# A change to a kernel

A Trainium2 kernel in Tile. Each change is traced through the code before it is run; then its result is given, and at the end why.

## The inputs

From the reference program:

~~~python
D_MODEL = 1024
BATCH = 1
SEQ = 1024
DEPTH = 1
HEAD_DIM = 64
HEADS_PER_GROUP = 8
DILATED_GROUPS = ((128, 1), (512, 4), (2048, 16))
N_GROUPS = len(DILATED_GROUPS)
N_ATTN_HEADS = N_GROUPS * HEADS_PER_GROUP
ATTN_W = N_ATTN_HEADS * HEAD_DIM
ATTN_OUT_W = HEADS_PER_GROUP * HEAD_DIM
BLOCK = 128
REL_BUCKETS = 32
REL_MAX_DISTANCE = 2048
CONV_CHANNELS = D_MODEL
CONV_WIDTH = 31
FFN_HIDDEN = -(-8 * D_MODEL // (3 * 256)) * 256
IN_W = 3 * ATTN_W + 2 * CONV_CHANNELS + 2 * D_MODEL
RMS_EPS = 1e-6
LN_EPS = 1e-5
NEG_INF = -1e30
kernel_name = "hybrid_dilated_attn_conformer_conv_gated_block"
_drawn_inputs = setup_inputs
def setup_inputs(seed: int = 0) -> dict:
    key = jax.random.key(seed)
    ks = jax.random.split(key, 20)
    f32 = jnp.float32
    def nrm(k, shape, scale):
        return jax.random.normal(k, shape, f32) * scale
    def gain(k, shape):
        return 1.0 + 0.05 * jax.random.normal(k, shape, f32)
    return {
        "x": jax.random.normal(ks[0], (BATCH, SEQ, D_MODEL), f32),
        "rel_bias_table": nrm(ks[1], (REL_BUCKETS, N_ATTN_HEADS), 0.2),
        "g_pre_mix": gain(ks[2], (DEPTH, D_MODEL)),
        "w_in": nrm(ks[3], (DEPTH, D_MODEL, IN_W), D_MODEL ** -0.5),
        "b_glu": nrm(ks[4], (DEPTH, 2 * CONV_CHANNELS), 0.02),
        "w_dw": nrm(ks[5], (DEPTH, CONV_WIDTH, CONV_CHANNELS), CONV_WIDTH ** -0.5),
        "b_dw": nrm(ks[6], (DEPTH, CONV_CHANNELS), 0.02),
        "g_conv_ln": gain(ks[7], (DEPTH, CONV_CHANNELS)),
        "b_conv_ln": nrm(ks[8], (DEPTH, CONV_CHANNELS), 0.02),
        "w_conv_out": nrm(ks[9], (DEPTH, CONV_CHANNELS, D_MODEL), CONV_CHANNELS ** -0.5),
        "b_conv_out": nrm(ks[10], (DEPTH, D_MODEL), 0.02),
        "w_attn_out": nrm(ks[11], (DEPTH, ATTN_OUT_W, D_MODEL), ATTN_OUT_W ** -0.5),
        "w_mix_out": nrm(ks[12], (DEPTH, D_MODEL, D_MODEL), D_MODEL ** -0.5),
        "g_post_mix": gain(ks[13], (DEPTH, D_MODEL)),
        "g_pre_ffn": gain(ks[14], (DEPTH, D_MODEL)),
        "w_ffn_in": nrm(ks[15], (DEPTH, D_MODEL, 2 * FFN_HIDDEN), D_MODEL ** -0.5),
        "w_ffn_out": nrm(ks[16], (DEPTH, FFN_HIDDEN, D_MODEL), FFN_HIDDEN ** -0.5),
        "g_post_ffn": gain(ks[17], (DEPTH, D_MODEL)),
    }
def setup_inputs(seed=0):
    import zlib
    import numpy as np
    out = dict(_drawn_inputs(seed))
    spreads = {}
    factors = {'b_glu': 3.046, 'b_conv_ln': 3.637}
    for name, (base, spread) in spreads.items():
        noise = np.random.default_rng([zlib.crc32(name.encode()), seed]).standard_normal(out[name].shape)
        drawn = base * np.exp(spread * noise) if base else spread * noise
        out[name] = __import__('jax').numpy.asarray(drawn.astype(out[name].dtype))
    for name, factor in factors.items():
        out[name] = (out[name] * factor).astype(out[name].dtype)
    return out
~~~

## The kernel

This version passes the check below. Parts that the changes do not touch are left out, as marked.

~~~python
from contextlib import ExitStack
from collections import deque
import math
import concourse.bass as bass
import concourse.tile as tile
from concourse import mybir
from concourse._compat import with_exitstack
F32 = mybir.dt.float32
F32R = mybir.dt.float32r
F16 = mybir.dt.float16
BF16 = mybir.dt.bfloat16
I32 = mybir.dt.int32
AF = mybir.ActivationFunctionType
OP = mybir.AluOpType
AX = mybir.AxisListType
T = 1024
D = 1024
KT = 8
H = 512
FF = 2816
FT = FF // 128
# ... lines 22 to 26 left out
ROOT = 1 / 32
# ... lines 28 to 31 left out
TINY, W_TOP, H_TOP, A_TOP = 2.0 ** -60, 2.0 ** -13, 256.0, 2.0 ** -13
# ... lines 33 to 36 left out
PLAIN = 2
# ... lines 38 to 45 left out
def f(ap):
    return ap if ap.dtype == F16 else ap.bitcast(F32)
class Build:
    def __init__(self, ctx, tc, aps):
        self.tc, self.nc = tc, tc.nc
        self.__dict__.update(aps)
        self.small = ctx.enter_context(tc.tile_pool(name="small", bufs=1))
# ... lines 53 to 59 left out
        self.jobs, self.sent, self.queued = [], 0, 0
        self.f16, self.pre, self.planned, self.scale, self.peak = set(), set(), set(), {}, {}
        self.wsplit = self.nc.vector
    def slot(self, dt=F32, shape=None):
        self.uid += 1
        return self.pool.tile(shape or [128, 1024], dt, tag="b", bufs=NSLOT, name=f"b{self.uid}")
# ... lines 66 to 68 left out
    def half(self, dt=F32, shape=None):
        self.uid += 1
        return self.pool.tile(shape or [128, 512], dt, tag="c", bufs=NHALF, name=f"c{self.uid}")
# ... lines 72 to 79 left out
    def bank(self, tag="g"):
        self.uid += 1
        return self.psum.tile([128, 512], F32, tag=tag, bufs=self.tags[tag], name=f"p{self.uid}")
    def tiny(self, n, tag, bufs, dt=F32):
        self.uid += 1
        return self.small.tile([128, n], dt, tag=tag, bufs=bufs, name=f"{tag}{self.uid}")
    def power(self, dst, src):
        self.nc.vector.tensor_scalar(dst.bitcast(I32), src.bitcast(I32), 0x7F800000, None, op0=OP.bitwise_and)
    def peaks(self, i):
        nc = self.nc
        m = self.tiny(2, "pk", 4)
# ... lines 91 to 97 stand in the diff
        if n == 2:
            self.nc.scalar.activation(p, m[:, 0:1], AF.Identity, bias=m[:, 1:2])
        else:
            self.nc.scalar.copy(p, m[:, 0:1])
        return p
    def bound(self, a, p):
        nc = self.nc
        ps = self.bank(self.stag)
        nc.tensor.matmul(ps[:, 0:1], self.ones16, p, start=True, stop=True)
# ... lines 107 to 112 stand in the diff
        a, w, u = t[:, 0:1], t[:, 1:2], t[:, 2:5]
        self.bound(a, self.peak.pop(i))
        nc.vector.reciprocal(w, a)
        nc.vector.tensor_scalar(u, self.unscale[i >= self.fi0], a, None, op0=OP.mult)
# ... lines 117 to 122 stand in the diff
    def input_scales(self):
        nc = self.nc
# ... lines 125 to 139 stand in the diff
            g = self.small.tile([128, 8], F32, name=f"hg{e}")
            nc.vector.tensor_scalar(g, self.col8(c), t[:, 1:2], None, op0=OP.mult)
            self.gain.append(g)
            self.unscale.append(t[:, 2:5])
            self.top.append(t[:, 1:2])
    def early_scales(self, groups):
        nc = self.nc
        m = self.small.tile([128, 24], F32, name="em")
        t = self.small.tile([128, 5], F32, name="cs")
        self.conv_bias = self.small.tile([128, 8], F32, name="cb")
        for c, x, k in ((0, C_GLN, 32), (1, C_BLN, 1)):
            nc.scalar.activation(self.junk[:, :8], self.col8(x), AF.Square, scale=k * A_TOP, accum_out=m[:, c:c + 1])
        pa = self.total(m[:, 0:2], 2)
        yield 6
        self.bound(t[:, 0:1], pa)
        nc.vector.reciprocal(t[:, 1:2], t[:, 0:1])
        yield 2
        todo = [(e, j) for e, jobs in enumerate(groups) for j in jobs]
        x, ends = None, {len(jobs) + 2 + sum(len(y) for y in groups[:e]): e for e, jobs in enumerate(groups)}
        for n in range(2, len(todo) + 3):
            if x is not None:
                nc.scalar.activation(self.junk, x, AF.Square, scale=W_TOP, accum_out=m[:, n - 1:n])
            x = None
            if n < len(todo) + 2:
                x = self.slot()
                nc.sync.dma_start(x, self.jobs[todo[n - 2][1]][0])
            yield 3
            if n in ends:
                jobs = groups[ends[n]]
                r = self.tiny(1, "er", 2)
                nc.vector.tensor_reduce(r, m[:, n - len(jobs):n], AX.X, OP.add)
                yield 1
                p = self.total(r, 1)
                yield 6
                u = self.small.tile([128, 5], F32, name=f"es{ends[n]}")
                self.bound(u[:, 0:1], p)
                nc.vector.reciprocal(u[:, 1:2], u[:, 0:1])
                nc.vector.tensor_scalar(u[:, 2:5], self.unscale[0], u[:, 0:1], None, op0=OP.mult)
                for j in jobs:
# ... lines 179 to 183 left out
        nc.vector.tensor_scalar(self.conv_bias, self.col8(C_BCO), t[:, 1:2], w, op0=OP.mult, op1=OP.mult)
        nc.vector.tensor_scalar(self.vun, self.scale[groups[0][0]][1], 1 / (KEEP * P_TOP), None, op0=OP.mult)
        self.act_scale, self.conv_un = t[:, 1:2], t[:, 4:5]
    stag = "s"
    def col8(self, c):
        return self.par[:, c:c + 8]
    def bg(self, g):
        e = [g, 0]
        self.gens.append(e)
        return e
    ticks, conv_sums = 0, False
    def later(self, n, step):
        self.plan.setdefault(self.ticks + n, []).append(step)
    def tick(self):
        self.ticks += 1
        for step in self.plan.pop(self.ticks, ()):
# ... lines 200 to 202 left out
        for e in list(self.gens):
            if e[1] > 0:
                e[1] -= 1
                continue
# ... lines 207 to 211 left out
    def beat(self):
        if self.fine is None:
            return
        self.credit += self.RATE
        while self.credit >= 1 and self.fine is not None:
            self.credit -= 1
            if next(self.fine, self) is self:
                self.fine = None
    T, sums = None, None
    def first_sums(self, e):
        while self.T is None:
# ... lines 223 to 235 left out
    def load_ahead(self, i):
        while self.sent < min(len(self.jobs), i + 1):
            j = self.sent
            src, n, kind = self.jobs[j]
            self.raw[j] = self.ring() if kind == "row1" else self.slot()
            self.nc.sync.dma_start(self.raw[j][:, :n], src)
            self.sent += 1
    def part(self, i, c):
        nc = self.nc
        n = self.jobs[i][1]
# ... lines 246 to 250 left out
        if i in self.f16:
            self.scaled_parts(hi[:, s], lo[:, s], r[:, s], self.scale[i][0])
# ... lines 253 to 260 left out
    def scaled_parts(self, hi, lo, x, w):
        self.nc.scalar.activation(hi, x, AF.Copy, scale=w)
        self.nc.vector.scalar_tensor_tensor(lo, x, w, hi, op0=OP.mult, op1=OP.subtract)
# ... lines 264 to 272 left out
    def quarters(self, i, c):
# ... lines 274 to 279 left out
        half = i in self.f16
        sw = None if not half or i in self.pre else self.scale[i][0]
# ... lines 282 to 327 left out
    def weights(self, i):
# ... lines 329 to 340 left out
        return self.hl.pop(i)
    def ready(self, jobs, load, peaks, scales, parts):
        i = jobs[-1]
        if load is not None:
            self.later(load, lambda: self.load_ahead(i))
        if i not in self.f16:
            self.later(parts[0], lambda: self.queue_split(i))
            return
        self.planned.update(jobs)
        if i not in self.early:
            self.later(peaks, lambda: self.peaks(i))
            self.later(scales, lambda: self.scales(i))
        if self.jobs[i][2] == "row2":
            todo = [lambda c=c: self.prescale(i, c) for c in range(2 if i in self.pre else 0)]
            todo += [lambda c=c: self.quarters(i, c) for c in range(3)]
        else:
            todo = [lambda j=j, c=c: self.part(j, c) for j in jobs for c in range(2)]
        for k, x in zip(parts, todo, strict=True):
            self.later(k, x)
    def timed(self, now, then, after):
# ... lines 361 to 364 left out
        if after:
            self.later(14, lambda: self.load_ahead(after[-1]))
        return [self.hl.pop(i) for i in now]
    def pair(self, i):
        J = self.jobs
# ... lines 370 to 374 left out
        if n < len(J) and J[n][2] == "row1":
# ... lines 376 to 380 left out
            todo += [(k, lambda c=c: self.quarters(n + 1, c)) for c, k in enumerate(PC)]
            if self.conv_sums:
                todo.append((22, self.channel_sum))
            self.queued = n + 2
        elif n < len(J):
            self.ready((n, n + 1), 2, 9, 18, (20, 22, 24, 26))
            self.later(16, lambda: self.load_ahead(n + 3))
        for k, s in todo:
            self.plan.setdefault(t + k, []).append(s)
        return self.hl[i]
    def unit(self, w, rhs, nk):
        nc = self.nc
        ps = self.bank()
        hi, lo = w
        for kt in range(nk):
# ... lines 396 to 408 left out
        for kt in range(4):
# ... lines 410 to 415 left out
    def winograd(self, W, T, f11, f12, f21, f22):
        nc = self.nc
        X, Z = self.bank(), self.bank()
        x1, x2, v1 = self.half(), self.half(), self.half()
        self.prod(X, W["A11"], T["B11"], True, False)
        nc.scalar.copy(x1, X)
        self.prod(Z, W["A12"], T["B21"], True, True)
        rest = f11(Z, x1)
        Z = x1 = None
        self.prod(X, W["S2"], T["T2"], False, False)
        nc.scalar.copy(x2, X)
        V = self.bank()
# ... lines 428 to 435 left out
        self.prod(X, W["S3"], T["T3"], False, False)
        rest = f22(X, v1)
        v1 = None
        self.prod(V, W["S4"], T["B22"], False, True)
        if rest:
            rest()
        rest = f12(V, x2)
        V = x2 = None
        self.prod(X, W["A22"], T["T4"], False, True)
# ... lines 445 to 456 stand in the diff
            t1 = self.half()
            nc.vector.tensor_tensor(t1, b11, b12, op=OP.subtract)
            nc.vector.scalar_tensor_tensor(b11, t1, -1.0, b22, op0=OP.mult, op1=OP.subtract)
            keep("T1", t1)
            yield 1
            keep("T2", b11)
            yield 3
# ... lines 464 to 469 stand in the diff
            keep("T3", b22)
            yield 1
            keep("T4", b21)
            yield 0
    def rstd(self, acc, n, eps_col, gap=3):
        nc = self.nc
        nt = n // 128
        ps = self.bank("s")
# ... lines 478 to 480 left out
        st = self.tiny(8, "st", 2)
        rs = self.tiny(8, "rs", 2)
        nc.scalar.activation(st[:, :nt], ps[:, :nt], AF.Sqrt, bias=eps_col)
        nc.vector.reciprocal(rs[:, :nt], st[:, :nt])
# ... lines 485 to 490 left out
        for b in range(0, nt, 4):
            pb = self.bank("s")
            for t in range(b, min(nt, b + 4)):
                nc.tensor.transpose(pb[:, (t - b) * 128:(t - b + 1) * 128],
                                    rs[:, t:t + 1].to_broadcast([128, 128]), self.ident)
            out.append(pb)
        return out
    def consts(self):
        nc = self.nc
        self.ident = self.small.tile([128, 128], F32, name="ident")
        nc.gpsimd.dma_start(self.ident, self.p_ident)
        tab = self.small.tile([33, 24], F32, name="tab")
# ... lines 503 to 505 left out
        self.mean_col = self.small.tile([128, 1], F32, name="mean_col")
        nc.vector.memset(self.mean_col, 1.0 / D)
        self.junk = self.small.tile([128, 1024], BF16, name="junk")
        self.ones16 = self.small.tile([128, 128], BF16, name="ones16")
        nc.vector.memset(self.ones16, 1.0)
        self.eps_rms = self.small.tile([128, 1], F32, name="eps_rms")
        nc.vector.memset(self.eps_rms, RMS_EPS)
        self.eps_ln = self.small.tile([128, 1], F32, name="eps_ln")
        nc.vector.memset(self.eps_ln, LN_EPS)
        warm = self.tiny(1, "warm", 1)
        nc.scalar.activation(warm, self.eps_ln, AF.Square)
    def col(self, c):
        return self.par[:, c:c + 1]
    def bias_lines(self):
# ... lines 520 to 527 left out
        for g in range(3):
            oh, nxt = nxt, load(g + 1) if g < 2 else None
            ps = self.bank()
# ... lines 531 to 540 left out
            self.rep.append(rep)
            yield 14
    def bias_tile(self, g, hp):
        nc = self.nc
        bt = self.tiny(512, "bt", 2)
# ... lines 546 to 551 left out
    def start(self, jobs):
        nc = self.nc
        n = len(jobs)
        xs = [self.slot() for _ in range(KT)]
        for i in jobs:
            self.raw[i] = self.slot()
        self.sent = self.queued = jobs[-1] + 1
        self.gains = self.small.tile([128, 8], F32, name="gains")
        nc.scalar.dma_start(self.gains, self.p_par[:, C_PRE:C_PRE + 8])
        w = [(self.raw[i], self.jobs[i][0]) for i in jobs]
# ... lines 562 to 571 left out
        for kt in range(2, KT):
            nc.sync.dma_start(xs[kt], self.xT[kt])
        self.par = self.small.tile([128, NPAR], F32, name="par")
        nc.gpsimd.dma_start(self.par, self.p_par)
        banks = [[self.bank() for _ in range(2)] for _ in range(n)]
        W = [(self.slot(F32R), self.slot(F32R)) for _ in range(n)]
        self.hH, self.hL, acc = [], [], None
        def weight_parts(i, kt):
            s = slice(kt * 128, (kt + 2) * 128)
            wh, wl = W[i]
            nc.scalar.copy(wh[:, s], self.raw[jobs[i]][:, s])
            nc.vector.tensor_tensor(wl[:, s], self.raw[jobs[i]][:, s], f(wh[:, s]), op=OP.subtract)
# ... lines 584 to 590 left out
        for kt in range(KT):
# ... lines 592 to 613 left out
        for kt in range(KT):
# ... lines 615 to 632 left out
        for hf in range(2):
# ... lines 634 to 640 left out
        for kt in range(KT + 1):
# ... lines 642 to 656 left out
    def gate_out(self, j, sg, hf, ps, raw, un=1.0):
# ... lines 658 to 662 left out
        nc.scalar.activation(s, ps, AF.Sigmoid, bias=self.col(C_BG + j), scale=un)
    def glu_out(self, j, sg, hf, ps, raw, un=None):
# ... lines 665 to 680 left out
        for hf in range(2):
# ... lines 682 to 686 left out
        for hf in range(2):
# ... lines 688 to 705 left out
    def conv(self):
# ... lines 707 to 718 left out
        nxt, src = fetch(0), None
        yield 0
        for b in range(8):
# ... lines 722 to 726 left out
            src = src or phases(nxt)
# ... lines 728 to 748 left out
            src = ahead
# ... lines 750 to 777 left out
    def glu_pair(self, j, job):
# ... lines 779 to 781 left out
        sw, un, neg, _ = self.scale[job]
# ... lines 783 to 915 left out
    def values(self, g, hp):
        x = self.slot(F16, [128, 2 * T])
        d = x.rearrange("p (u e) -> p u e", u=8)
        src = self.d_v[g, hp]
# ... lines 920 to 963 left out
    def attention(self):
        live, s, total = {}, 0, 96
# ... lines 966 to 1014 left out
    def att_s(self, a, p, V, u):
        nc = self.nc
        g, hp, ops, bt, st = p
        if g == 0:
            blocks = [u - 1, u] if u else [u]
        elif g == 1:
            blocks = [u - 1, u] if u % 2 else [u]
        else:
            blocks = [u]
        n = 128 * len(blocks)
        q, k = slice(u * 128, (u + 1) * 128), slice(blocks[0] * 128, blocks[0] * 128 + n)
        ps = self.bank("s")
# ... lines 1027 to 1046 left out
    def tokens_out(self, g, dst, src):
# ... lines 1048 to 1050 left out
        else:
            d = dst.rearrange("(b p c) e -> b p c e", b=2, c=4)
            for b in range(2):
                self.nc.gpsimd.dma_start(d[b], src[:, b::2, :])
    def att_t(self, a):
        nc = self.nc
        nb = len(a["blocks"])
        ps = self.bank("t")
        for hh in range(2):
            for kb in range(nb):
                i = hh * nb + kb
                nc.tensor.transpose(ps[:, i * 128:(i + 1) * 128],
                                    a["sp"][:, hh * 256 + kb * 128:hh * 256 + (kb + 1) * 128], self.ident)
# ... lines 1064 to 1069 left out
    def att_l(self, a):
        hi, lo = a["pt"]
        ps = a.pop("ps")
        n = 2 * len(a["blocks"]) * 128
        self.nc.vector.scalar_tensor_tensor(lo[:, :n], ps[:, :n], P_TOP, hi[:, :n], op0=OP.mult, op1=OP.subtract)
    def att_p(self, a):
        nc = self.nc
        g, hp, u, nb = a["g"], a["hp"], a["u"], len(a["blocks"])
        if u % 4 == 0:
            self.ob = self.bank("o")
        ps = self.ob
        hi, lo = a["pt"]
        for hh in range(2):
            y = ps[:, u % 4 * 128 + hh * 64:u % 4 * 128 + hh * 64 + 64]
            for i, kb in enumerate(a["blocks"]):
# ... lines 1085 to 1096 left out
        if u == 7:
            if g < 2:
                self.tokens_out(g, self.d_att[g, hp], self.O.rearrange("p (u e) -> p u e", u=8))
            else:
                self.merges.append(self.bg(self.merge(hp, a["p"][4], self.O)))
            self.O = None
    def merge(self, hp, st, last):
# ... lines 1104 to 1110 left out
        t = self.tiny(96, "mrg", 2)
# ... lines 1112 to 1114 left out
        nc.vector.tensor_reduce(m, low.rearrange("p g u e -> p u e g"), AX.X, OP.min)
        nc.vector.tensor_tensor(w, low, m.unsqueeze(1).to_broadcast([128, 3, 8, 2]), op=OP.subtract)
# ... lines 1117 to 1119 left out
        nc.vector.tensor_reduce(m, tot.rearrange("p g u e -> p u e g"), AX.X, OP.add)
        nc.vector.reciprocal(r, m)
        x = t[:, 16:32]
        nc.vector.tensor_scalar(x, x, self.vun, None, op0=OP.mult)
        nc.vector.tensor_tensor(w, w, r.unsqueeze(1).to_broadcast([128, 3, 8, 2]), op=OP.mult)
        for g in range(3):
            y = O[g].rearrange("p (u h c) -> p u h c", u=8, h=2)
            a = w[:, g].unsqueeze(3).to_broadcast([128, 8, 2, 64])
# ... lines 1128 to 1139 left out
        for h in range(2):
            ps = self.bank("t")
            for i in range(4):
                u = h * 4 + i
                nc.tensor.transpose(ps[:, i * 128:(i + 1) * 128], O[0][:, u * 128:(u + 1) * 128], self.ident)
# ... lines 1145 to 1147 left out
            if hp > 1:
                nc.vector.tensor_tensor(lo.rearrange("p (m u) -> p u m", u=8)[:, h * 4:h * 4 + 4], y, f(a),
                                        op=OP.subtract)
# ... lines 1151 to 1161 left out
            self.OT[hp] = self.both(x)
            x = None
    spare = None
    def packed(self):
        if self.spare is None:
            x = self.slot(F16, [128, 2 * T])
            self.spare = x[:, T:]
# ... lines 1169 to 1179 stand in the diff
    def conv_norm(self):
        nc = self.nc
        ones = self.ones
        mean = self.slot()
        A = []
        def load():
            A.append(self.slot())
# ... lines 1187 to 1190 left out
        for hf in range(2):
            s = slice(hf * H, (hf + 1) * H)
            ps = self.bank("s")
# ... lines 1194 to 1198 left out
        for b in range(10):
            if b < 4:
                load()
            if b < 8:
                nc.vector.tensor_tensor(A[b], A[b], mean, op=OP.subtract)
            if 0 < b < 9:
                q.append(self.slot())
                nc.scalar.activation(q[-1], A[b - 1], AF.Square)
            if b > 2:
                p = q.pop(0)
# ... lines 1209 to 1213 left out
        pb = yield from self.rstd(q[0], T, self.eps_ln, 8)
        rs = self.slot()
        for hf in range(2):
# ... lines 1217 to 1219 left out
        for b in range(9):
            if b < 8:
                nc.vector.tensor_tensor(A[b], A[b], rs, op=OP.mult)
            if b:
# ... lines 1224 to 1227 left out
                act.append(o)
# ... lines 1229 to 1233 left out
        for b in range(8):
            o = act.pop(0)
            hi, lo = self.two(T)
            for hf in range(2):
                s = slice(hf * H, (hf + 1) * H)
                self.scaled_parts(hi[:, s], lo[:, s], o[:, s], self.act_scale)
                yield 3
            self.cop.append((hi, lo))
            o = None
    def rstd_rows(self, m, e):
        nc = self.nc
        v = self.tiny(4, "rr", 4)
# ... lines 1246 to 1248 left out
        nc.vector.reciprocal(r, t)
# ... lines 1250 to 1253 left out
    def residual(self, banks, x, gain, out, gap=0):
        nc = self.nc
        ss = self.tiny(4, "ss", 4)
        for nh in range(2):
            nc.scalar.activation(out[:, nh * H:(nh + 1) * H], banks[nh], AF.Square, scale=ROOT, accum_out=ss[:, nh:nh + 1])
# ... lines 1259 to 1262 left out
        for nh in range(2):
            s = slice(nh * H, (nh + 1) * H)
            nc.vector.scalar_tensor_tensor(out[:, s], banks[nh], r, gain[:, s], op0=OP.mult, op1=OP.mult)
# ... lines 1266 to 1270 left out
    def mix_norm(self, tt, banks, x):
        nc = self.nc
        x2 = self.ring()
        yield from self.residual(banks, x, self.g_mix, x2)
# ... lines 1275 to 1277 left out
        ss = self.tiny(4, "ss", 4)
        nc.scalar.activation(hn, x2, AF.Square, scale=ROOT, accum_out=ss[:, 0:1])
        r = self.rstd_rows(ss[:, 0:1], self.eps_rms)
        nc.scalar.activation(hn, x2, AF.Copy, scale=r)
        self.hn[tt // 4].append(hn)
        if tt % 4 == 3:
            yield 8
            op, y = [], None
            for kt in range(8):
                ps = self.bank("s")
                for i in range(4):
                    nc.tensor.transpose(ps[:, i * 128:(i + 1) * 128], self.hn[tt // 4][i][:, kt * 128:(kt + 1) * 128], self.ident)
                if y is not None:
                    op.append(self.split(y, H, F16))
# ... lines 1292 to 1304 left out
def build(ctx, tc, aps):
    B = Build(ctx, tc, aps)
# ... lines 1307 to 1309 left out
    def job(src, n=1024, kind=""):
# ... lines 1311 to 1331 left out
    B.fi0 = fi[0][0]
    B.f16 = {*range(glu_jobs[3][0], ao[0]), *range(B.fi0, len(J))}
    B.early = [i for p in vj.values() for i in p] + co
    B.pre = {*range(glu_pairs[0] - 1, min(vj[0, 0]))}
    B.d_conv = [B.dram.tile([128, 1024], F32, name=f"dconv{b}") for b in range(8)]
    B.d_ga = [B.dram.tile([128, 1024], F32, name=f"dga{b}") for b in range(8)]
    B.d_u = [B.dram.tile([128, 1024], F32, name=f"du{b}") for b in range(8)]
    B.d_qk = {(g, hp): [B.dram.tile([256, 1024], F16, name=f"d{n}{g}{hp}") for n in "kq"]
              for g in range(3) for hp in range(4)}
    B.d_gc = [B.dram.tile([128, 1024], F32, name=f"dgc{b}") for b in range(8)]
    B.d_x2 = [B.dram.tile([128, 1024], F32, name=f"dx2{t}") for t in range(8)]
    B.d_q = {n: [B.dram.tile([128, H], F32, name=f"dq{n}_{p}") for p in range(FT // 2)]
             for n in ("A11", "A12", "A22", "S1", "S2", "S3", "S4")}
    B.d_att = {(g, hp): B.dram.tile([T, 128], F32, name=f"datt{g}{hp}") for g in range(2) for hp in range(4)}
    B.d_v = {(g, hp): B.dram.tile([T, 256], F16, name=f"dv{g}{hp}") for g in range(3) for hp in range(4)}
    B.d_ot = [B.dram.tile([128, 1024], F32, name=f"dot{p}") for p in range(2)]
    B.d_st = {(g, hp): B.dram.tile([T, 4], F32, name=f"dst{g}{hp}") for g in range(2) for hp in range(4)}
    def u_out(j, x):
        nc.sync.dma_start(B.d_u[j], x)
        B.un = j + 1
    B.vn, B.un = 0, 0
    j0 = (glu_jobs[0][0], glu_jobs[0][1], glu_jobs[1][0])
    B.banks(g=6, s=2)
    banks = B.start(j0)
    sgs = [B.slot(), B.slot()]
    for hf in range(2):
        B.gate_out(0, sgs[0], hf, banks[0][hf], True)
    for hf in range(2):
        B.glu_out(0, sgs[0], hf, banks[1][hf], True)
    u_out(0, sgs[0])
    for hf in range(2):
        B.gate_out(1, sgs[1], hf, banks[2][hf], True)
    banks = None
    B.stag = "g"
    B.banks(g=5, cv=3)
# ... lines 1367 to 1372 left out
    B.hH, B.hL = B.new
    xs = [[x[:, hf * H:(hf + 1) * H] for x in B.xs] for hf in range(2)]
    B.new = B.xs = B.rs = None
    h = [[(x[:, hf * H:(hf + 1) * H], y[:, hf * H:(hf + 1) * H]) for x, y in zip(B.hH, B.hL)] for hf in range(2)]
    qs = B.bg(B.quarter_sums(xs, (h[0][:4], h[0][4:], h[1][4:]), F16))
# ... lines 1378 to 1389 left out
        for hf in range(2):
# ... lines 1391 to 1404 left out
        B.wsplit = nc.gpsimd
        B.conv_sums = True
        B.bg(conv)
    B.summed = beside
    B.PIECE = 4
# ... lines 1410 to 1415 left out
    B.CONV = (1, 1, 1, 0, 1)
# ... lines 1417 to 1420 left out
    B.T = None
    B.wsplit = nc.vector
    B.PIECE = 4
    for _ in conv:
        pass
    B.gens = [e for e in B.gens if e[0] is not conv]
    B.conv_sums = False
    while B.to_sum:
        B.channel_sum()
    assert bl not in B.gens and es not in B.gens
    B.banks(g=2, s=2, t=2, o=2)
    B.bank("s")
    B.stag = "s"
    B.OT, B.merges = {}, []
# ... lines 1435 to 1437 left out
    for i, (g, hg) in enumerate(vj):
# ... lines 1439 to 1442 left out
        elif i == 4:
            assert cn not in B.gens
            B.later(20, lambda: B.load_ahead(co[0]))
    B.RATE = RU
    B.PIECE = 3
    for n in range(LATE):
        plain_gate(8 - LATE - EARLY + n, late[n], False)
    B.hH = B.hL = None
# ... lines 1451 to 1456 left out
    ws = {}
    for n, hf in [(0, 0), (1, 0), (0, 1), (1, 1)] + [(n, hf) for n in range(2, 8) for hf in range(2)]:
        if hf == 0:
            ws[n] = B.weights(co[n])
            mg[n] = nxt
            nxt = gate_load(B.d_gc[n + 1]) if n < 7 else (gate_load(B.d_ga[0]), gate_load(B.d_gc[0]))
        if B.tags["g"] == 2 and B.fine is None and not any(e in B.gens for e in B.merges):
            B.banks(g=6, s=2)
        if n == 4 and hf == 0:
            op = B.bg(B.out_parts())
        s = slice(hf * H, (hf + 1) * H)
        ps = B.unit(ws[n], lambda kt: tuple(x[:, s] for x in B.cop[kt]), KT)
# ... lines 1469 to 1472 left out
        if hf:
            B.later(9, lambda n=n: nc.sync.dma_start(B.d_gc[n], mg.pop(n)))
            c = None
            del ws[n]
    B.finish(op)
    B.cop = None
    assert B.fine is None
# ... lines 1480 to 1482 left out
        B.banks(g=6, s=2)
    mop = [[None] * 8, [None] * 8]
    rest = lambda: None
    B.PIECE = 1
    B.wsplit = nc.gpsimd
    for n in range(8):
        B.ahead = int(n >= 5)
        w = B.weights(ao[n])
        (c, y), nxt = nxt, (gate_load(B.d_ga[n + 1]), gate_load(B.d_gc[n + 1])) if n < 7 else None
        for hf in range(2):
# ... lines 1493 to 1500 left out
            rest = lambda x=x, c=c[:, s]: nc.vector.tensor_tensor(x[:, H:], c, f(x[:, :H]), op=OP.subtract)
    y = None
    rest()
    B.OT = None
    W = [B.weights(mx[0])]
    B.g_mix = B.row_gain(aps["g_mix_row"])
    B.stag = "s"
    B.hn, B.h2, B.h2f = [[], []], [None, None], [[], []]
    norms = []
    def load_x(tt):
        x = (B.half(), B.half())
        for nh in range(2):
            nc.sync.dma_start(x[nh], aps["x"][tt * 128:(tt + 1) * 128, nh * H:(nh + 1) * H])
        return x
    B.PIECE = 2
    xt = {0: load_x(0), 1: load_x(1)}
    singles = [i for p in fi[:PLAIN] for i in p]
    B.later(1, lambda: B.load_ahead(mx[-1]))
    for e, i in enumerate(singles):
        B.ready((i,), 6 + e, 17 + 2 * e, 35 + 6 * e, (84 + 6 * e, 87 + 6 * e))
    for tiles in ((0, 1), (2,), (3,), (4,), (5,), (6,), (7,)):
        banks = {tt: (B.bank(), B.bank()) for tt in tiles}
        for kt in range(KT):
            if len(W) == kt:
                B.ahead = int(kt < KT - 2)
                W.append(B.weights(mx[kt]))
            for tt in tiles:
                m = mop[tt // 4]
                o = (tt % 4) * 128
                for st, wt, a, b in ((m[kt][:, o:o + 128], W[kt][0], 1, 0), (m[kt][:, o:o + 128], W[kt][1], 0, 0),
                                     (m[kt][:, H + o:H + o + 128], W[kt][0], 0, 1)):
                    for nh in range(2):
                        nc.tensor.matmul(banks[tt][nh], st, wt[:, nh * H:(nh + 1) * H], start=bool(kt == 0 and a),
                                         stop=bool(kt == KT - 1 and b))
# ... lines 1535 to 1538 left out
        B.PIECE = 3
        m = None
        for tt in tiles:
            if tt % 4 == 3:
                mop[tt // 4] = None
            if tt < 6:
                xt[tt + 2] = load_x(tt + 2)
            for e in norms[:-1]:
                B.finish(e)
            norms.append(B.bg(B.mix_norm(tt, banks[tt], xt.pop(tt))))
    for e in norms[:-1]:
# ... lines 1550 to 1555 stand in the diff
        sub = nc.vector.tensor_tensor
        if a12 is None and a22 is None:
            s3 = B.half()
            sub(s3, a11, a21, op=OP.subtract)
            spill(p, "A11", a11)
            spill(p, "S3", s3)
        elif a12 is None:
# ... lines 1563 to 1565 left out
            sub(a11, a21, a11, op=OP.subtract)
            spill(p, "S2", a11)
        else:
            spill(p, "A12", a12)
            s4 = B.half()
            sub(s4, a12, a11, op=OP.subtract)
            spill(p, "S4", s4)
    def ffn_half(j, hf, W):
        o = B.half()
        ps = B.unit(W[0], B.rhs(B.h2[hf]), KT)
        nc.scalar.activation(o, ps, AF.Silu, scale=B.scale[fi[j][0]][1])
        ps = B.unit(W[1], B.rhs(B.h2[hf]), KT)
        nc.vector.scalar_tensor_tensor(o, ps, B.scale[fi[j][1]][1], o, op0=OP.mult, op1=OP.mult)
        held[j, hf] = o
    B.wsplit = nc.vector
    Ws, i = [], fi[PLAIN][1]
    B.ready((i - 1, i), 1, 12, 22, (24, 26, 30))
    B.later(46, lambda: B.load_ahead(i + 2))
    B.later(58, lambda: B.peaks(i + 2))
    for j in range(PLAIN):
        Ws.append((B.weights(fi[j][0]), B.weights(fi[j][1])))
        ffn_half(j, 0, Ws[j])
# ... lines 1588 to 1594 stand in the diff
        Ws[j] = None
    B.summed = lambda: None
# ... lines 1597 to 1603 stand in the diff
                sums(p, q[0], None, q[1], q[3])
                q[1] = q[3] = None
# ... lines 1606 to 1613 stand in the diff
    Wo, al, ws, T2, T3 = {}, {}, {}, {}, {}
    L, R = slice(0, H), slice(H, T)
    def w_load(p, r, c):
        if (p, r) not in Wo:
            Wo[p, r] = B.slot()
        s = (L, R)[c]
        nc.sync.dma_start(Wo[p, r][:, s], wo[2 * p + r][:, s])
    def a_load(k):
        if k < 7 * NP:
            x = B.half()
            nc.sync.dma_start(x, B.d_q[ORDER[k // NP][0]][k % NP])
            al[k] = x
    extra = [(p, 0, 1) for p in range(NP)] + [(p, 1, 1) for p in range(NP)]
    def loads(k):
# ... lines 1628 to 1630 left out
        while extra and (22 - len(extra)) * 30 <= 22 * (k - LEAD + 1):
            w_load(*extra.pop(0))
# ... lines 1633 to 1636 left out
    def splits(k):
        if k >= 7 * NP:
            return
        sub = nc.vector.tensor_tensor
        i, p = divmod(k, NP)
        name = ORDER[i][1]
        x = {"B11": (0, L), "T1": (0, L), "B21": (1, L), "B22": (1, R)}.get(name)
# ... lines 1644 to 1651 stand in the diff
        elif name == "T1":
            sub(t2(p), Wo[p, 1][:, L], t2(p), op=OP.subtract)
        elif name == "B22":
            x = Wo.pop((p, 0))
            sub(x[:, R], Wo.pop((p, 1))[:, R], x[:, R], op=OP.subtract)
            T3[p] = x[:, R]
        elif name == "T3":
            del T3[p]
        elif name == "T4" and p % 2:
            T2[p // 2] = None
    LEAD, AHEAD = 5, 3
    def first():
        yield 14
# ... lines 1665 to 1672 stand in the diff
            nc.vector.tensor_tensor(x, z, x, op=OP.add)
            s[0] = x
            return lambda: nc.scalar.activation(x, x, AF.Silu, scale=un)
        def f22(x, v):
            nc.vector.tensor_tensor(v, x, v, op=OP.add)
            s[1] = v
        def f12(z, x):
            nc.vector.tensor_tensor(x, z, x, op=OP.add)
# ... lines 1681 to 1686 stand in the diff
                    held[1] = x
# ... lines 1688 to 1693 stand in the diff
            else:
                held[0] = s[0]
# ... lines 1696 to 1707 stand in the diff
    C = [[B.slot() for _ in range(4)], []]
# ... lines 1709 to 1715 stand in the diff
        x2 = X2[h * 4 + t]
        square(h, t, c, src)
        o = C[h][t]
        nc.vector.tensor_tensor(o[:, s], src, gain[:, s], op=OP.mult)
        yield gap
        r = B.rstd_rows(SS[h][t][:, c:c + 1], SS[h][t][:, 2:3])
        yield gap
        for s in (L, R):
            nc.vector.scalar_tensor_tensor(o[:, s], o[:, s], r, x2[:, s], op0=OP.mult, op1=OP.add)
            nc.sync.dma_start(aps["out"][(h * 4 + t) * 128:(h * 4 + t + 1) * 128, s], o[:, s])
            yield gap
        C[h][t] = X2[h * 4 + t] = None
    X2, bg = {}, []
# ... lines 1729 to 1731 left out
    def snap(dst, banks):
        for t in range(4):
            nc.scalar.copy(dst[t], banks[t])
    def left0():
        for t in range(4):
# ... lines 1737 to 1740 left out
            nc.vector.tensor_scalar(SS[0][t][:, 2:3], SS[0][t][:, 0:1], RMS_EPS, None, op0=OP.add)
            nc.vector.tensor_tensor(o, o, gain[:, L], op=OP.mult)
            yield 2
    def right1():
        for t in range(4):
            c = C[1][t][:, R]
            square(1, t, 1, c)
            nc.vector.tensor_tensor(c, c, gain[:, R], op=OP.mult)
            nc.vector.tensor_scalar(SS[1][t][:, 2:3], SS[1][t][:, 1:2], RMS_EPS, None, op0=OP.add)
            yield 2
    def half0():
        for t in range(4):
# ... lines 1753 to 1755 left out
            yield from out_norm(0, t, (1, c), 1)
    X, Y = [B.bank("x") for _ in range(4)], None
    for i in range(7):
        if i == 1 or i == 3:
            Y = [B.bank("y") for _ in range(4)]
        acc = Y if i in (1, 3, 4) else X
        outer = i == 6
        def mm(t, k, first, last):
            a, w = al[k], ws[k]
# ... lines 1765 to 1769 left out
        for p in range(n):
            k = i * NP + p
            loads(k + LEAD)
            for t in range(4):
                mm(t, k, p == 0 and i in (0, 1, 3), p == NP - 1)
                if t == 0:
                    splits(k + AHEAD)
# ... lines 1777 to 1782 stand in the diff
            snap([c[:, R] for c in C[0]], X)
        elif i == 3:
            C[1] = [B.slot() for _ in range(4)]
            snap([c[:, R] for c in C[1]], Y)
            for t in range(4):
                x2_load(t)
        elif i == 4:
            bg.append(B.bg(half0()))
        elif i == 5:
            for t in range(4):
                x2_load(4 + t)
                c = C[1][t][:, R]
                nc.vector.tensor_tensor(c, X[t], c, op=OP.add)
            bg.append(B.bg(right1()))
    for t in range(4):
# ... lines 1798 to 1802 left out
        bg.append(B.bg(out_norm(1, t, (0, X[t]), 0)))
    al.clear()
    ws.clear()
    while any(e in B.gens for e in bg):
        B.tick()
    B.pctx.close()
    assert not B.gens, B.gens
    assert B.sent == len(J) and not B.pieces and not B.hl
# ... lines 1811 to 1816 left out
def kernel(**inputs):
    import numpy as np
    import concourse.bacc as bacc
    from concourse.bass_utils import run_bass_kernel_spmd
# ... lines 1821 to 1826 left out
    cols = np.concatenate([w_in[:, 0:3072], w_in[:, 4608:8704]], axis=1)
# ... lines 1828 to 1831 left out
    bg = g["b_glu"][0]
    par = np.concatenate([pc(g["g_pre_mix"][0]), pc(bg[:1024]), pc(bg[1024:]), dw, pc(g["b_dw"][0]),
                          pc(g["g_conv_ln"][0]), pc(g["b_conv_ln"][0]), pc(g["b_conv_out"][0]),
                          pc(g["g_post_mix"][0]), pc(g["g_pre_ffn"][0]), pc(g["g_post_ffn"][0])], axis=1)
    assert par.shape == (128, NPAR)
    off = 255 - np.arange(384)
    onehot = np.zeros((3, 33, 384), np.float32)
    for i, dil in enumerate(DILS):
# ... lines 1840 to 1845 left out
    arrays = {
        "xT": A(g["x"][0].T).reshape(8, 128, 1024),
        "w_in": tiles(cols, 8),
# ... lines 1849 to 1856 left out
        "w_fo": A(g["w_ffn_out"][0]).reshape(FT, 128, 1024),
# ... lines 1858 to 1863 left out
    aps = {n: nc.dram_tensor(n, a.shape, mybir.dt.from_np(a.dtype), kind="ExternalInput").ap()
           for n, a in arrays.items()}
    aps["out"] = nc.dram_tensor("out", (1024, 1024), F32, kind="ExternalOutput").ap()
    with tile.TileContext(nc) as tc:
        with_exitstack(build)(tc, aps)
    r = run_bass_kernel_spmd(nc, [arrays], core_ids=[0])
    return r.results[0]["out"][None]
~~~

## The check

Each version is built for the chip and then run in the instruction-level simulator with its race detector on. The run must end, and the outputs must be finite and agree with the reference within bounds. A version can fail by a data race, a semaphore race, a deadlock, NaN or inf, wrong values, a read of memory that it has not written, or a refusal by the build. The simulator fills memory that was never written with NaN and refuses most reads of bytes that still belong to an earlier tile. Tile gives a tile its slot at its first write; tiles of one tag take their slots in the order in which the code first writes them, while other ready work may be reordered; a deadlock over slots is found when the kernel is built.

## Change 1, to the kernel above

~~~diff
--- before.py
+++ after.py
@@ -91,7 +91,12 @@
         kind = self.jobs[i][2]
         raws = [self.raw[i - 1], self.raw[i]] if kind in ("row2", "second") else [self.raw[i]]
         for c, r in enumerate(raws):
-            nc.scalar.activation(self.junk, r, AF.Square, scale=W_TOP, accum_out=m[:, c:c + 1])
+            q = self.junk
+            if i == len(self.jobs) - 1:
+                q = self.half(BF16, [128, T])
+                self.squares.append(q)
+            nc.scalar.activation(q, r, AF.Square, scale=W_TOP, accum_out=m[:, c:c + 1])
+        q = None
         self.peak[i] = self.total(m, len(raws))
     def total(self, m, n):
         p = self.tiny(1, "pb", 4, BF16)
@@ -107,6 +112,20 @@
         nc.vector.tensor_scalar(a.bitcast(I32), ps[:, 0:1].bitcast(I32), 1, 0x7F800000,
                                 op0=OP.logical_shift_right, op1=OP.bitwise_and)
         nc.vector.tensor_scalar(a, a, 2.0 ** 64, TINY, op0=OP.mult, op1=OP.max)
+    def root(self, a, m):
+        nc = self.nc
+        ps = self.bank(self.stag)
+        nc.tensor.transpose(ps[:, :128], m.to_broadcast([128, 128]), self.ident)
+        nc.vector.tensor_reduce(a, ps[:, :128], AX.X, OP.max)
+        nc.vector.tensor_scalar(a.bitcast(I32), a.bitcast(I32), 1, 0x7F800000,
+                                op0=OP.logical_shift_right, op1=OP.bitwise_and)
+        nc.vector.tensor_scalar(a, a, 2.0 ** 64, TINY, op0=OP.mult, op1=OP.max)
+    def largest(self, k, c):
+        nc = self.nc
+        q, m = self.tiny(8, "pq", 2), self.tiny(1, "pm", 2)
+        nc.scalar.activation(q, self.col8(c), AF.Square, scale=k)
+        nc.vector.tensor_reduce(m, q, AX.X, OP.max)
+        return m
     def scales(self, i):
         nc = self.nc
         t = self.tiny(5, "sc", 8)
@@ -117,6 +136,19 @@
         self.scale[i] = w, t[:, 2:3], t[:, 3:4], t[:, 4:5]
         if self.jobs[i][2] == "second":
             self.scale[i - 1] = self.scale[i]
+    squares = []
+    def last_bound(self, dst):
+        nc = self.nc
+        ps = self.bank(self.stag)
+        for c, q in enumerate(self.squares):
+            for kt in range(KT):
+                nc.tensor.matmul(ps[:, c:c + 1], q[:, kt * 128:(kt + 1) * 128], self.ones16[:, 0:1],
+                                 start=kt == 0, stop=kt == KT - 1)
+        self.squares.clear()
+        v = self.tiny(2, "lb", 1)
+        a = self.unscale[1][:, 0:1]
+        nc.vector.tensor_scalar(v, ps[:, 0:2], a, a, op0=OP.mult, op1=OP.mult)
+        nc.vector.scalar_tensor_tensor(dst, v[:, 0:1], 2.0 ** 80, v[:, 1:2], op0=OP.mult, op1=OP.mult)
     def prescale(self, i, c):
         r = self.raw[i - 1 + c]
         self.nc.scalar.activation(r, r, AF.Copy, scale=self.scale[i][0])
@@ -125,15 +157,13 @@
         self.gain, self.unscale, self.top = [], [], []
         p = []
         for c in (C_PRE, C_PREF):
-            m = self.tiny(2, "pk", 4)
-            nc.scalar.activation(self.junk[:, :8], self.col8(c), AF.Square, scale=1 / H_TOP, accum_out=m[:, 0:1])
-            p.append(self.total(m, 1))
+            p.append(self.largest(1 / H_TOP, c))
         yield 6
         for e, c in enumerate((C_PRE, C_PREF)):
             if e:
                 yield 12
             t = self.small.tile([128, 5], F32, name=f"hs{e}")
-            self.bound(t[:, 0:1], p[e])
+            self.root(t[:, 0:1], p[e])
             nc.vector.reciprocal(t[:, 1:2], t[:, 0:1])
             for k, x in enumerate((1.0, -1.0, 0.125)):
                 nc.vector.tensor_scalar(t[:, 2 + k:3 + k], t[:, 0:1], x, None, op0=OP.mult)
@@ -445,12 +475,12 @@
         if rest:
             rest()
         f21(X)
-    def quarter_sums(self, B, blocks, dt=F32R):
+    def quarter_sums(self, B, blocks, dt=F32R, by=None):
         nc = self.nc
         T = {n: [] for n in ("T1", "T2", "T3", "T4")}
         T["B11"], T["B21"], T["B22"] = blocks
-        def keep(name, x):
-            x = self.split(x, H, dt)
+        def keep(name, x, by=None):
+            x = self.split(x, H, dt, None, by)
             T[name].append((x[:, :H], x[:, H:]))
         for i in range(4):
             b11, b12, b22 = B[0][i], B[1][i], B[1][i + 4]
@@ -464,6 +494,15 @@
         self.T = T
         for i in range(4):
             b11, b12, b21, b22 = B[0][i], B[1][i], B[0][i + 4], B[1][i + 4]
+            if by:
+                by.tensor_tensor(b22, b22, b12, op=OP.subtract)
+                nc.vector.scalar_tensor_tensor(b21, b11, -1.0, b21, op0=OP.mult, op1=OP.subtract)
+                yield 1
+                keep("T4", b21)
+                yield 0
+                keep("T3", b22, by)
+                yield 0
+                continue
             self.wsplit.tensor_tensor(b22, b22, b12, op=OP.subtract)
             nc.vector.scalar_tensor_tensor(b21, b11, -1.0, b21, op0=OP.mult, op1=OP.subtract)
             yield 0
@@ -1169,11 +1208,14 @@
             return x[:, :T]
         x, self.spare = self.spare, None
         return x
-    def split(self, src, n, dt=F32R):
+    def split(self, src, n, dt=F32R, w=None, by=None):
         nc = self.nc
         s = self.packed() if dt == F16 else self.slot(dt)
+        if w is not None:
+            self.scaled_parts(s[:, :n], s[:, 512:512 + n], src, w)
+            return s
         nc.scalar.copy(s[:, :n], src)
-        nc.vector.tensor_tensor(s[:, 512:512 + n], src, f(s[:, :n]), op=OP.subtract)
+        (by or nc.vector).tensor_tensor(s[:, 512:512 + n], src, f(s[:, :n]), op=OP.subtract)
         return s
     def rhs(self, ops):
         return lambda kt: (ops[kt][:, :512], ops[kt][:, 512:])
@@ -1550,6 +1592,32 @@
         B.finish(e)
     B.PIECE = 4
     held = {}
+    sq = B.small.tile([128, 2 * FT - 1], F32, name="sq")
+    sw = B.small.tile([128, FT], F32, name="sw")
+    fs = B.small.tile([128, 8], F32, name="fs")
+    a_top, a_scale, w_top, w_scale, f_un, f_root = (fs[:, i:i + 1] for i in range(6))
+    def measure(n, x):
+        nc.scalar.activation(B.junk[:, :H], x, AF.Square, scale=W_TOP, accum_out=sq[:, n:n + 1])
+    def w_square(n):
+        x = B.slot()
+        nc.sync.dma_start(x, aps["w_fo"][n])
+        B.later(14, lambda: nc.scalar.activation(B.junk, x, AF.Square, scale=W_TOP, accum_out=sw[:, n:n + 1]))
+    def power_of(dst, inv, cols):
+        nc.vector.tensor_reduce(dst, cols, AX.X, OP.max)
+        yield 2
+        B.root(dst, dst)
+        yield 0
+        nc.vector.reciprocal(inv, dst)
+    def activation_power():
+        yield 5
+        yield from power_of(a_top, a_scale, sq)
+        nc.vector.tensor_tensor(f_un, a_top, w_top, op=OP.mult)
+        nc.vector.tensor_scalar(f_root, f_un, ROOT, None, op0=OP.mult)
+    def weight_power():
+        yield 9
+        B.last_bound(sq[:, 0:1])
+        yield 1
+        yield from power_of(w_top, w_scale, sw)
     def spill(p, name, x):
         nc.sync.dma_start(B.d_q[name][p], x)
     def sums(p, a11, a12, a21, a22):
@@ -1588,7 +1656,7 @@
     B.finish(norms[-1])
     B.g_mix = None
     h2 = [[(x[:, :H], x[:, H:]) for x in y] for y in B.h2]
-    qs = B.bg(B.quarter_sums(B.h2f, (h2[0][:4], h2[0][4:], h2[1][4:]), F16))
+    qs = B.bg(B.quarter_sums(B.h2f, (h2[0][:4], h2[0][4:], h2[1][4:]), F16, nc.gpsimd))
     h2 = None
     for j in range(PLAIN):
         ffn_half(j, 1, Ws[j])
@@ -1597,7 +1665,7 @@
     B.first_sums(qs)
     B.h2 = B.h2f = None
     for j in range(0, PLAIN, 2):
-        def plain_sums(n, p=j // 2, q=[held.pop((j + e, hf)) for e in range(2) for hf in range(2)]):
+        def plain_sums(n, p=j // 2, q=[held[j + e, hf] for e in range(2) for hf in range(2)]):
             if n == 0:
                 sums(p, q[0], None, q[1], None)
             elif n == 1:
@@ -1606,8 +1674,12 @@
             else:
                 sums(p, q[0], q[2], None, None)
                 q.clear()
+        for n, x in enumerate([held[j + e, hf] for e in range(2) for hf in range(2)]):
+            B.later((10, 11, 12, 15)[n], lambda n=n, x=x: measure(2 * j + n + 1, x))
+        x = None
         for n in range(3):
             B.later(30 + 5 * n + j, lambda n=n, f=plain_sums: f(n))
+        held.clear()
     NP = FT // 2
     ORDER = (("A11", "B11"), ("A12", "B21"), ("S2", "T2"), ("S1", "T1"), ("S4", "B22"), ("S3", "T3"), ("A22", "T4"))
     wo = aps["w_fo"]
@@ -1644,8 +1716,8 @@
         x = Wo[p, x[0]][:, x[1]] if x else T3[p] if name == "T3" else t2(p)
         if name == "T2":
             sub(x, Wo[p, 1][:, R], Wo[p, 0][:, L], op=OP.subtract)
-        al[k] = B.split(al[k], H)
-        ws[k] = B.split(x, H)
+        al[k] = B.split(al[k], H, F16, a_scale)
+        ws[k] = B.split(x, H, F16, w_scale)
         if name == "B21":
             x = Wo[p, 0]
             sub(x[:, L], x[:, R], x[:, L], op=OP.subtract)
@@ -1665,8 +1737,9 @@
         for k in range(AHEAD):
             splits(k)
             yield 3
+    w_sent, done = 0, None
     for j in range(PLAIN, FT):
-        s = [None, None]
+        s, results = [None, None], []
         un, neg = None, None
         p, odd = divmod(j, 2)
         def f11(z, x):
@@ -1681,6 +1754,7 @@
             def rest():
                 nc.scalar.activation(x, x, AF.Silu, scale=un)
                 nc.vector.scalar_tensor_tensor(x, s[1], neg, x, op0=OP.mult, op1=OP.mult)
+                results.append(x)
                 if odd:
                     sums(p, held[0], None, held[1], x)
                 else:
@@ -1688,6 +1762,7 @@
             return rest
         def f21(x):
             nc.vector.scalar_tensor_tensor(s[0], x, neg, s[0], op0=OP.mult, op1=OP.mult)
+            results.append(s[0])
             if odd:
                 sums(p, held[0], s[0], held[1], None)
                 held.clear()
@@ -1696,12 +1771,25 @@
                 sums(p, held[0], None, held[1], None)
         w = B.pair(fi[j][1])
         un, neg = B.scale[fi[j][1]][1:3]
+        if j > PLAIN:
+            for c, x in enumerate(done):
+                B.later(1 + c, lambda c=c, x=x, n=2 * j - 1: measure(n + c, x))
+            done = x = None
+            for c in range(1 + (j < 8)):
+                if w_sent < FT:
+                    B.later(1 + 4 * c, lambda n=w_sent: w_square(n))
+                    w_sent += 1
+        if j == FT - 2:
+            assert w_sent == FT
+            B.bg(weight_power())
         if j == FT - 1:
+            B.bg(activation_power())
             for k in range(LEAD):
                 loads(k)
             B.bg(first())
         B.winograd(w, B.T, f11, f12, f21, f22)
-        w = None
+        w, done = None, results if j < FT - 1 else None
+        results = None
     B.T = None
     gain = B.row_gain(aps["g_ffn_row"])
     B.banks(x=4, y=4)
@@ -1709,7 +1797,7 @@
     SS = [[B.tiny(4, "so", 8) for _ in range(4)] for _ in range(2)]
     def square(h, t, c, src):
         q = B.half()
-        nc.scalar.activation(q, src, AF.Square, scale=ROOT, accum_out=SS[h][t][:, c:c + 1])
+        nc.scalar.activation(q, src, AF.Square, scale=f_root, accum_out=SS[h][t][:, c:c + 1])
     def out_norm(h, t, last, gap):
         c, src = last
         s = (L, R)[c]
@@ -1777,6 +1865,7 @@
             del al[k], ws[k]
         if i == 0:
             snap([c[:, L] for c in C[0]], X)
+            nc.vector.tensor_scalar(gain, gain, f_un, None, op0=OP.mult)
         elif i == 1:
             bg.append(B.bg(left0()))
         elif i == 2:
~~~

### Trace

1. The diff, hunk by hunk.
- `peaks`: for the last job, the Square output goes to a BF16 [128, 1024] tile of tag "c", appended to `self.squares`.
- `root`, `largest`: transpose to PSUM [:, :128], max, power of two; new tiny tags "pq" and "pm".
- `last_bound`: 16 matmuls into `ps[:, 0:2]`, then `v`, then `dst`.
- `input_scales`: max replaces sum.
- `quarter_sums`, `split`: `by` engine and `w` scale.
- New small tiles `sq` [128, 43], `sw` [128, 22], `fs` [128, 8]; `measure`, `w_square`, `power_of`, two generators.
- `held.pop` becomes `held[...]` with a later `held.clear()`; four `measure` calls per plain pair.
- `splits`: F16 with scales `a_scale`, `w_scale`.
- FFN loop: `results`, `done`, `w_sent`, scheduling.
- `square` scale becomes `f_root`; `gain` is multiplied by `f_un`.

2. Does `sq` have every column written? FT = 22, so it has 43 columns, 0 to 42. Plain j=0 gives n = 0..3 and columns 1..4. In the loop, j > PLAIN = 2 measures the previous j's results at 2j-1 and 2j: j=3 gives 5, 6; j=12 gives 23, 24; j=21 gives 41, 42. Results of j=21 are not measured; column 0, from `last_bound`, bounds them. 1 + 4 + 38 = 43 columns, each filled once.

3. Does `sw` fill? `w_sent` rises by 1+(j<8). For j=3..7 two each give 10; j=8..19 gives 12, total 22. At j=20 the block above the assert runs with `w_sent` = 22, so it adds none, and `assert w_sent == FT` holds. The last `w_square(21)` is planned at j=19 with delay 1, and its Square 14 ticks later. `weight_power` starts at j=20 and yields 9, then 1, then reads `sw`. One `winograd` contains seven products, so its ticks should exceed 15; the prod body is omitted. The plan of j=19 is then served before j=20. The column writes therefore precede the reduction in program order.

4. Is `self.squares` filled when `last_bound` runs? The last job is `len(self.jobs) - 1`, the second of the pair for j=21. It is used through `B.pair(fi[j][1])`, and its peaks are planned while an earlier pair is current. The pair body with those counts is left out; the `ready` path for a plain pair uses 9 for peaks and 18 for scales. `weight_power` is registered after `B.pair` at j=20, so its first step falls on tick 1 and `last_bound` on about tick 11. If peaks land on tick 9, as in the visible `else` branch, two tiles exist by then. The row1 branch has omitted lines, so its exact tick is not printed. An empty list would leave the PSUM read without a write; the deliberate yield of 9 lies after a peak tick of 9.

5. Is the column-0 bound mathematically right? Each q is (raw·2^-13)^2 per weight, with partitions as rows within a k tile. `matmul(ps[:, c], q[:, kt slice], ones16[:, 0:1])` sums q over partitions for each output column of the block, accumulated over kt: the squared column norm, if raw is laid out k-tile by k-tile with 128 outputs. Job tiles are [128, 1024] with that slicing in `weight_parts`. `unscale[1][:, 0:1]` is `t[:, 2:3]`, the a of the norm gain. v = norm²·2^-26·a². The product of both is |gate|²·|up|² bounds times 2^-52 times a⁴, times 2^80 gives 2^28. The target is (product)²·2^-26·512 columns of accumulation (2^-17). With a ≈ gmax·root scaling by 1/H_TOP = 2^-8, a ≈ gmax·2^-8·(power rounding), so a⁴ contributes 2^-32. The normalised activation of D=1024 gives |h|² ≤ 1024·g² per token, so for two factors 2^20·g⁴. Total true bound: norms·2^20·g⁴·2^-17 = 2^3; the computed value is norms·2^28·2^-32·g⁴ = 2^-4 before a's rounding. Is it too low?

6. Correct the scale of a. In `root`, the integer shift by one halves the exponent field, and the multiply by 2^64 restores bias. For value v with field E = 127+e, the shifted pattern has field floor(E/2) and, after 2^64, unbiased exponent floor((127+e)/2)-63, about e/2 or (e+1)/2. So a is about sqrt(v) = gmax/256, within a factor near 2 below. The sum bound in step 5 is Cauchy–Schwarz over a token with a whole 1024 norm, a worst case no drawn token reaches. A typical |gate·up| is about norms·g², near 1 for unit norms; maxima are around 10 to 20. Column 0 with norms near 1 and g≈1.15 is about 2^-4, while a measured column, sum over 512 of (s)²·2^-26, is about 2^-17·0.3. So column 0 dominates by orders of magnitude and bounds |x|²·2^-26 up to |x| = sqrt(2^-4·2^26) = 2^11.

7. What does that leave for precision? a_top ≈ 2^-2 to 2^-3, so a_scale = 4 to 8. Activations of size about 0.4 become about 2 to 3 in F16, hi plus lo; lo about 2^-11 of that with 10 bits down to the F16 subnormal floor 2^-24. The total residual is about 2^-22 to 2^-25, small against 1. Overflow would need |x| > 8000, well above any value. Quarter sums of up to four keep below it.

8. Is w_scale sane? Each `sw` column sums 1024 squares of w ≈ 2816^-0.5 = 0.019 at 2^-26: 0.36·2^-26 ≈ 2^-27.5. Root gives about 2^-14, so w_scale ≈ 2^14, and w·scale ≈ 0.019·16384 = 310, largest 1700, sums of four about 3400. F16's 65504 holds it. TINY 2^-60 does not act. f_un = a_top·w_top ≈ 2^-17, and products of scaled values return through it: `f_root` for squares and `gain` for outputs.

9. Are all readers of output banks covered by f_un? `gain` is multiplied on VectorE after i == 0, before `left0` (bg at i == 1) reads it. `square` uses `f_root`; its omitted callers pass through it. The eps add uses `SS`, already true scale. `rstd_rows` gives r, and o = src·gain·r + x2 is consistent.

10. Are `a_scale` and `w_scale` written before the splits? `activation_power` is registered at j=21 before `first`; it yields 5, then 2, then 0, ending near tick 9 to 11, while `first` yields 14. `done` at j=21 measures columns 41, 42 at ticks 1 and 2, before the reduction at tick 7. `w_top` is written in j=20. Order holds, and Tile adds the waits.

11. Are the operands legal? `root(dst, dst)` passes a [128,1] F32 broadcast to transpose with F32 `ident`, as `rstd` does. `last_bound` matmuls BF16 by BF16 into F32. Column 1's `start` clears has_written for the bank after column 0 has finished, so column 0's data stays, as the Trainium skill's "PSUM — Partial Sum Buffer" states. GpSimd `by.tensor_tensor` touches SBUF sources b22, b12 and a split tile, no PSUM. Scalars f_root and w are [128,1] F32. `v` is used with scalars a, a of one dtype.

12. Mixed dtypes in the output matmul: al and ws are both F16 after the change, and `mm` is partly omitted; it reads slices of both. F16 tiles come from `packed`, which hands out [128, 2T] halves; `split` writes :512 and 512:1024, within T = 1024.

13. Slots: `packed` pairs two splits in one 4 KiB slot, so the pairing al[k], ws[k] is released together; a leftover `spare` from an odd count could mix pairs. Splits come two per k, so a leftover spare shifts pairing by one, holding at most one extra slot. `measure` at 10..15 precedes the first `plain_sums` at 30. `done` holds two halves only until ticks 1 and 2, but does `sums` at the end of the previous j also overwrite those tiles, so that `measure` then reads spilled differences?

14. For odd j, `sums(p, held[0], s[0], held[1], None)` does `s4 = a12 - a11` in a new half and keeps a12 intact. `sums(p, held[0], None, held[1], x)` takes the branch with a12 None, a22 given, whose lines 1563–1565 are omitted; it visibly writes `sub(a11, a21, a11)`, which changes only a11. In the even j, a11 = held[0] is `s[0]`, appended in `results`; it is changed only in the odd j's calls. The even results are measured at ticks 1 and 2 of the odd j, before the first `rest` there. For j odd, x = a22 may be altered in the omitted lines, which would change a maximum by a small factor; column 0 dominates anyway.

15. The two halves of tag "c" in `squares` live from peaks to `last_bound`; the extra load on NHALF is small. `w_square` slots live 14 ticks, two at most from j<8 plus overlap; NSLOT is not printed. The new small bytes are 172+88+32 plus tiny tags, under 0.5 KiB per partition.

16. Forecast. Arithmetic, columns and ordering close. The riskiest access is `last_bound` reading `squares`, closed by `yield 9` following the peak tick, with slot pressure from `w_square` next. No printed line yields a fault, so the version is expected to pass.

Verdict before the run: it passes the check (chance of passing: 77 in 100).

### Result

The version read memory that it had not written, or went out of bounds.

~~~text
RuntimeError: Attempt to read data for sbuf tensor sq_11494 (id: 1144) accessed memory that's partially uninitialized
~~~

## Trying a fix

The message says that a read of `sq` meets partly unwritten bytes. Its one reader is the `tensor_reduce` over all 43 columns in `activation_power`. The change's line `lambda n=n, x=x: measure(2 * j + n + 1, x)` binds `n` and `x`, but leaves `j` to be looked up when the step runs. The steps are planned for ticks 10, 11, 12 and 15, likely reached while `for j in range(PLAIN, FT)` has `j` at 2. The four plain squares then go to columns 5 to 8, which the passes `j` = 3 and 4 write again, and columns 1 to 4 stay unwritten. The column number must be fixed when the step is planned, as the later call does with `n=2 * j - 1`. A memset would only hide the four missing measurements.

~~~diff
--- before.py
+++ after.py
@@ -1676,5 +1676,5 @@
                 q.clear()
         for n, x in enumerate([held[j + e, hf] for e in range(2) for hf in range(2)]):
-            B.later((10, 11, 12, 15)[n], lambda n=n, x=x: measure(2 * j + n + 1, x))
+            B.later((10, 11, 12, 15)[n], lambda n=2 * j + n + 1, x=x: measure(n, x))
         x = None
         for n in range(3):
~~~

The default is evaluated at `j` = 0, so the plain tiles fill columns 1 to 4. Passes 3 to 21 fill 5 to 42 and `last_bound` fills 0, which makes 43. The other new deferred calls bind their numbers or use function locals. No tile, slot or instruction is added. What remains is a fault hidden behind this read, in the F16 output products or their range. The power of two keeps a sum of four parts below 65504, so a pass is likely. Chance of passing: 90 in 100.

The patched version passed the check.

The run confirms the patch: with the column number fixed when each lambda is made, the version passes, though it was not run on a chip. That the deferred calls came while `j` was 2 remains the try's guess about left-out ticks; the failing run did not show which columns were written. The patch cures the fault, adds no order and gives up no part of the change. The printed code shows no other place to mend.

## Why change 1 failed

The rule is Python's: a lambda looks up a free name when it is called, and a default is evaluated when the lambda is made. Before the change no deferred `measure` existed, and `plain_sums` was safe because it takes `p=j // 2` as a default.

A chip would be exposed too (not run): leftover SBUF bytes enter the maximum that sets `a_top` and `a_scale`. A large leftover gives a wrong scale, while a small one would probably do no harm, since by step 6's estimate column 0 dominates.

The trace in hindsight. Step 2 went wrong: "Plain j=0 gives n = 0..3 and columns 1..4". It evaluated the expression as if it ran when the lambda is made. Step 13 placed the calls at ticks 10 to 15 without asking what `j` is then. The diff shows the contrast: `x=x, n=2 * j - 1: measure(n + c, x)`, `n=w_sent` and `p=j // 2` all bind their loop values as defaults. The next loop over `j` is printed too.

Step 5 also compared the wrong quantities. Its 2^3 sums 512 elements at their worst case. For the largest single activation, the bound with the same numbers is 2^20 · 2^-26 = 2^-6, below the computed 2^-4, so its closing doubt had no ground. Step 6 put `a` "within a factor near 2 below" the root, but its own exponents, e/2 or (e+1)/2, put `a` within a factor of sqrt(2) on either side. Step 4 left the tick of the last peaks open, and step 16 nevertheless called that access closed. Step 16 also said that the columns close and that "No printed line yields a fault"; the printed lambda does.

To carry over. When a change queues lambdas for later ticks, list every free name in each body and check whether a later loop rebinds it before the call. Then recount the written columns with the value at call time.
